# A change to a kernel

A Trainium2 kernel in Tile. Each change is traced through the code before it is run; then its result is given, and at the end why.

## The inputs

From the reference program:

~~~python
D_MODEL = 1024
BATCH = 1
SEQ = 256
DEPTH = 2
GRID_W = 64
CTX_LEN = 256
D_FF = 2816
N_MOD = 9
EPS = 1e-6
HY_C = 256
HY_GROUPS = 4
HY_ORDER = 2
HY_BANDS = 16
HY_EMB = 1 + 2 * HY_BANDS
HY_FFN = 64
HY_DECAY_TARGET = 1e-2
HY_FAST_PCT = 0.3
HY_SLOW_PCT = 1.5
HY_WINDOW_SHIFT = 0.05
SG_C = 256
SG_GROUPS = 4
SG_CHUNK = 128
MLA_HEADS = 8
MLA_NOPE = 64
MLA_ROPE = 32
MLA_V = 64
MLA_Q_RANK = 384
MLA_KV_RANK = 256
MLA_SCALE = (MLA_NOPE + MLA_ROPE) ** -0.5
ROPE_BASE = 10000.0
Q_BLOCK = 128
MIX_WIDTH = HY_C + SG_C + MLA_HEADS * MLA_V
OFF_SG = 3 * HY_C
OFF_Q = OFF_SG + 2 * SG_C
OFF_KV = OFF_Q + MLA_Q_RANK
OFF_KR = OFF_KV + MLA_KV_RANK
N_IN = OFF_KR + MLA_ROPE
kernel_name = "hybrid_hyena_sgu_mla_dit_trunk"
~~~

The reference program's inputs, by name, type and shape:

~~~text
x: float32 [1, 256, 1024]
c: float32 [1, 1024]
ctx: float32 [1, 256, 1024]
c_ctx: float32 [1024]
ada_w: float32 [2, 1024, 9216]
ada_b: float32 [2, 9216]
ffn1_wg: float32 [2, 1024, 2816]
ffn1_wu: float32 [2, 1024, 2816]
ffn1_wd: float32 [2, 2816, 1024]
w_in: float32 [2, 1024, 1952]
w_out: float32 [2, 1024, 1024]
hy_conv_w: float32 [2, 3, 768]
hy_conv_b: float32 [2, 768]
hy_w1: float32 [2, 33, 64]
hy_b1: float32 [2, 64]
hy_w2: float32 [2, 64, 64]
hy_b2: float32 [2, 64]
hy_w3: float32 [2, 64, 1024]
hy_freq: float32 [2, 2, 64]
hy_bias: float32 [2, 2, 256]
sg_ln_g: float32 [2, 256]
sg_ln_b: float32 [2, 256]
sg_w: float32 [2, 4, 128, 128]
sg_b: float32 [2, 4, 128]
mla_q_norm: float32 [2, 384]
mla_w_uq: float32 [2, 384, 768]
mla_kv_norm: float32 [2, 256]
mla_w_ukv: float32 [2, 256, 1024]
ffn2_wg: float32 [2, 1024, 2816]
ffn2_wu: float32 [2, 1024, 2816]
ffn2_wd: float32 [2, 2816, 1024]
final_norm: float32 [1024]
~~~

## The kernel

This version passes the check below. Parts that the changes do not touch are left out, as marked.

~~~python
import math
from contextlib import ExitStack
import numpy as np
import concourse.bass as bass
import concourse.tile as tile
from concourse import mybir
from concourse._compat import with_exitstack
F32 = mybir.dt.float32
F32R = mybir.dt.float32r
I32 = mybir.dt.int32
AF = mybir.ActivationFunctionType
ALU = mybir.AluOpType
AX = mybir.AxisListType
P = 128
D = 1024
KD = D // P
DEPTH = 2
# ... lines 18 to 24 left out
N_MOD = 9
# ... lines 26 to 38 left out
C_FW = C_ID + P
C_IV = C_FW + 512
C_TE = C_IV + 512
# ... lines 42 to 52 left out
F_END = F_KG + 2
# ... lines 54 to 72 left out
def tile_trunk(ctx: ExitStack, tc: tile.TileContext, xT, cT, ada_f, ada_w, w_up, w_dn, w_in, w_v, w_uq, w_ukv, w_out,
               cst, pp, fp, sgp, hyb, fnorm, out):
    nc = tc.nc
    V, A, G, PE = nc.vector, nc.scalar, nc.gpsimd, nc.tensor
    base = ctx.enter_context(tc.tile_pool(name="base", bufs=1))
    wp = ctx.enter_context(tc.tile_pool(name="wp", bufs=4))
    tp = ctx.enter_context(tc.tile_pool(name="tp", bufs=3))
    sm = ctx.enter_context(tc.tile_pool(name="sm", bufs=4))
    ps = ctx.enter_context(tc.tile_pool(name="ps", bufs=4, space=bass.MemoryType.PSUM))
    def bank(tag, bufs):
        return ps.tile([P, 512], F32, tag=tag, name=tag, bufs=bufs)
    def mm_bank():
        return bank("mm", 3)
    def dn_bank():
        return bank("dn", 2)
    def ms_bank():
        return bank("ms", 2)
    cw = base.tile([P, KD, 2], F32, name="cw")
    A.dma_start(out=cw, in_=cT)
    ppt = base.tile([P, DEPTH, F_END], F32, name="ppt")
    A.dma_start(out=ppt, in_=pp)
# ... lines 94 to 101 stand in the diff
    kre = base.tile([P, 2, 512], F32, name="kre")
    kim = base.tile([P, 2, 512], F32, name="kim")
    modv = [base.tile([P, N_MOD, 2, KD], F32, name=f"modv{l}") for l in range(DEPTH)]
    cc = base.tile([P, KD, 32], F32, name="cc")
    V.memset(cc, 0.0)
    pick = base.tile([P, 2, 32], F32, name="pick")
    V.memset(pick, 0.0)
# ... lines 109 to 124 stand in the diff
        raw = wp.tile([P, 1024], F32, tag="raw", name="raw", bufs=4)
# ... lines 126 to 141 stand in the diff
        t = sm.tile([P, 4], F32, tag="rt", name="rt")[:, :n]
        V.tensor_scalar(out=a, in0=srcs[0], scalar1=scale, scalar2=EPS, op0=ALU.mult, op1=ALU.add)
        for src in srcs[1:]:
            V.scalar_tensor_tensor(out=a, in0=src, scalar=scale, in1=a, op0=ALU.mult, op1=ALU.add)
        V.tensor_scalar(out=y.bitcast(I32), in0=a.bitcast(I32), scalar1=-0.5, scalar2=1597463007.0,
                        op0=ALU.mult, op1=ALU.add)
        for _ in range(3):
            V.scalar_tensor_tensor(out=t, in0=y, scalar=-0.5, in1=y, op0=ALU.mult, op1=ALU.mult)
# ... lines 150 to 158 stand in the diff
        return rsqrt([st[:, i * n:(i + 1) * n] for i in range(len(parts))], n, scale)
    def spread(col, n):
        bc = ms_bank()
        for j in range(n):
            PE.matmul(bc[:, j * P:(j + 1) * P], lhsT=col[:, j:j + 1].to_broadcast([P, P]), rhs=ident,
                      start=True, stop=True)
        return bc
    todo = [(l, m, k) for l in range(DEPTH) for m in (0, 1, 2, 3, 4, 7, 5, 6, 8) for k in range(KD)][2 * KD:]
    here, rows, sums = [], [], []
    def ada_load(tile_of):
        if todo:
            l, m, k = todo.pop(0)
            raw = tile_of()
            nc.sync.dma_start(out=raw, in_=ada_w[l, m, k])
            here.append((l, m, k, raw))
# ... lines 174 to 180 stand in the diff
                        V.tensor_scalar(out=sums[s], in0=raw, scalar1=cc[:, k, s:s + 1], scalar2=None, op0=ALU.mult)
                    else:
                        V.scalar_tensor_tensor(out=sums[s], in0=raw, scalar=cc[:, k, s:s + 1], in1=sums[s],
                                               op0=ALU.mult, op1=ALU.add)
            if k == KD - 1:
                p = bank("ad", 1)
                for s in range(2):
                    for q in range(4):
                        PE.matmul(p[32 * q:32 * q + 32, 0:256], lhsT=pick[:, s, :],
                                  rhs=sums[s][:, q * 256:(q + 1) * 256], start=(s == 0), stop=(s == 1))
                sums.clear()
                row = tp.tile([P, 256], F32, tag="arow", name="arow", bufs=2)
                A.copy(out=row, in_=p[:, :256])
                rows.append((l, m, row))
    def ada_flush():
        while rows:
            l, m, row = rows.pop(0)
            pt = ms_bank()
            for j in range(2):
                PE.transpose(pt[:, j * P:(j + 1) * P], row[:, j * P:(j + 1) * P], ident)
            src = pt[:, 0:256].rearrange("p (j q r) -> p j q r", j=2, q=4)
            for s in range(2):
                V.tensor_tensor(out=modv[l][:, m, s, :].rearrange("p (q j) -> p j q", j=2), in0=src[:, :, :, s],
# ... lines 204 to 224 stand in the diff
            for s in range(T // 256):
                c = slice(s * 256, (s + 1) * 256)
                A.activation(q[:, c], x[:, d, c], AF.Square)
            parts.append(q)
        else:
            sq = tp.tile([P, 512], F32, tag="t0", name="sq")
            A.activation(sq[:, :T], x[:, d, :T], AF.Square)
            eng.tensor_tensor(out=parts[0][:, :T], in0=parts[0][:, :T], in1=sq[:, :T], op=ALU.add)
    def norm(parts, T):
        with tc.manual_schedule(engines={DVE}):
            return spread(col_rstd(parts, T // P, 1.0 / D), T // P)
# ... lines 236 to 279 stand in the diff
            def step(k, which):
                c = slice(k * P, (k + 1) * P)
# ... lines 282 to 306 stand in the diff
        ps_ = [b() for b in banks]
        for (wh, wl), p, n in zip(ws, ps_, widths):
            for k in range(KD):
# ... lines 310 to 343 stand in the diff
            V.scalar_tensor_tensor(out=x[:, d, c], in0=psum[:, c], scalar=modv[l][:, m, s, d:d + 1], in1=x[:, d, c],
                                   op0=ALU.mult, op1=ALU.add)
    def ffn(l, f, T, h, nxt, steps, side=None):
        m0 = 6 * f
        with ExitStack() as es:
            fx = es.enter_context(tc.tile_pool(name=f"side{l}{f}", bufs=1, reuse_waits="tile"))
            fpool = es.enter_context(tc.tile_pool(name=f"ffn{l}{f}", bufs=1, reuse_waits="tile"))
            ah = fpool.tile([P, 8, 512], F32R, name="ah")
            al = fpool.tile([P, 8, 512], F32R, name="al")
            def tile_a():
                return fx.tile([P, 1024], F32, tag="araw", name="araw", bufs=3)
            def tile_s():
                return fx.tile([P, 1024], F32, tag="asum", name="asum", bufs=2)
# ... lines 357 to 402 stand in the diff
                ada_flush()
                for _ in range(min(n, left[0])):
                    while ahead[0] > 0 and len(here) < 3:
                        ada_load(tile_a)
# ... lines 407 to 413 stand in the diff
                        pass
                for i, m in enumerate(range(f0, f1)):
# ... lines 416 to 422 stand in the diff
                    V.tensor_tensor(out=a[:, :T], in0=sg[:, :T], in1=got[m, 1][:, :T], op=ALU.mult)
                    split(ah[:, i, :T], al[:, i, :T], a[:, :T])
# ... lines 425 to 430 stand in the diff
                n = f1 - f0
                for d in range(KD):
                    wh, wl = load_w(w_dn[l, f, d, :, f0 * P:f1 * P], n * P)
                    p = dn_bank()
                    for i in range(n):
                        c = slice(i * P, (i + 1) * P)
                        mm3(p[:, :T], (wh[:, c], wl[:, c]), (ah[:, i, :T], al[:, i, :T]), i == 0, i == n - 1)
                    slot(0 if end else 1)
                    residual(l, m0 + 2, d, T, p)
                    if end and h is not None:
                        if d == 0:
                            h.shifts()
                        h.ahead(d)
                    elif end:
                        squares(d, T, parts)
            assert left[0] == 0
            return h or parts
    def sine(o, p, b, f, a, n):
        V.tensor_scalar(out=a, in0=p, scalar1=b, scalar2=f, op0=ALU.add, op1=ALU.mult)
        V.tensor_scalar(out=n, in0=a, scalar1=1.0 / (2.0 * math.pi), scalar2=ROUND, op0=ALU.mult, op1=ALU.add)
        V.tensor_scalar(out=n, in0=n, scalar1=ROUND, scalar2=None, op0=ALU.subtract)
        for c in (TWO_PI_1, TWO_PI_2, TWO_PI_3):
            V.scalar_tensor_tensor(out=a, in0=n, scalar=-c, in1=a, op0=ALU.mult, op1=ALU.add)
        V.tensor_scalar(out=a, in0=a, scalar1=PI_IN, scalar2=-PI_IN, op0=ALU.min, op1=ALU.max)
        A.activation(o, a, AF.Sin)
    def filters(l, tile_of):
        small, w3, kt, work = tile_of(), tile_of(), tile_of(), tile_of()
        A.dma_start(out=small[0:64, 0:256], in_=cst[0:64, C_Z:C_END])
        A.dma_start(out=small[0:64, 256:256 + G_W3], in_=fp[l, :, 0:G_W3])
        A.dma_start(out=w3[0:64], in_=fp[l, :, G_W3:G_END])
        A.dma_start(out=kt, in_=cst[:, C_KT:C_Z])
        A.dma_start(out=work[0:1, 512:1024], in_=hyb[l])
# ... lines 463 to 477 left out
        hs = tile_of().rearrange("p (t c) -> p t c", t=2)
# ... lines 479 to 492 left out
        V.tensor_tensor(out=hs[0:1, 0, :], in0=hs[0:1, 0, :], in1=work[0:1, 512:1024], op=ALU.add)
        for dst, src, off, up in ((kre, hs, 0, 0), (kim, hd, 2 * P, 1)):
# ... lines 495 to 499 left out
            odd = tp.tile([P, 512], F32, tag="t0", name="odd")
            A.copy(out=odd, in_=pk[1])
            V.tensor_tensor(out=dst[:, 0, :], in0=odd, in1=pk[0], op=ALU.add)
            if up == 0:
                V.tensor_tensor(out=dst[:, 1, :], in0=pk[0], in1=odd, op=ALU.subtract)
            else:
                V.tensor_tensor(out=dst[:, 1, :], in0=odd, in1=pk[0], op=ALU.subtract)
            yield
    def mixing(l, mod, nxt):
        last = l == DEPTH - 1
        S = 1 if last else 2
        T = 256 * S
        NT = T // P
        with ExitStack() as es:
            pm = es.enter_context(tc.tile_pool(name=f"mix{l}", bufs=1, reuse_waits="tile"))
            z = pm.tile([P, 6, 512], F32, name="z")
            gu = pm.tile([P, 2, 512], F32, name="gu")
            ya = pm.tile([P, 4, 512], F32, name="ya")
            y = [z[:, 4], z[:, 5], gu[:, 0], gu[:, 1]] + [ya[:, i] for i in range(4)]
            qctx = ExitStack()
            pq = qctx.enter_context(tc.tile_pool(name=f"mixq{l}", bufs=1, reuse_waits="tile"))
            qh = pq.tile([P, 3, 512], F32R, name="qh")
            ql = pq.tile([P, 3, 512], F32R, name="ql")
            kh = pq.tile([P, 2, 512], F32R, name="kh")
            kl = pq.tile([P, 2, 512], F32R, name="kl")
            kr = pq.tile([P, 512], F32, name="kr")
            qt_ = pq.tile([P, C_KR - C_TE], F32, name="qt")
            tab = pq.tile([P, C_TE - C_FW], F32, name="tab")
            rkc = pq.tile([P, 4], F32, name="rkc")
            rqc = pq.tile([P, 4], F32, name="rqc")
            fwd = tab[:, 0:512].rearrange("p (e f) -> p e f", e=2)
            inv = tab[:, 512:1024].rearrange("p (e f n) -> p e f n", e=2, f=2)
            qtab = (qt_[:, 0:512], qt_[:, 512:1024])
# ... lines 533 to 539 stand in the diff
            rope = ph.tile([P, 2, 2, ROPE], F32, name="rope")
            def proj(i, n):
                return products([w_in[l, i]], [mm_bank], [n], hh, hl)[0]
            def gained(p, n, hi, lo, g, sq, first):
                A.activation(hi, p[:, :n], AF.Copy, scale=g)
                V.scalar_tensor_tensor(out=lo, in0=p[:, :n], scalar=g, in1=hi, op0=ALU.mult, op1=ALU.subtract)
                if first:
                    A.activation(sq[:, :n], p[:, :n], AF.Square)
                else:
                    t = tp.tile([P, 512], F32, tag="t0", name="gsq")
                    A.activation(t[:, :n], p[:, :n], AF.Square)
                    G.tensor_tensor(out=sq[:, :n], in0=sq[:, :n], in1=t[:, :n], op=ALU.add)
            first = mod.first([w_in[l, i] for i in range(3)], (512, 512, T))
            A.dma_start(out=rope, in_=cst[:, C_KR:C_KT].rearrange("p (b x r) -> p b x r", b=2, x=2))
            A.dma_start(out=sg, in_=sgp[l])
            A.dma_start(out=qt_, in_=cst[:, C_TE:C_KR])
            A.dma_start(out=tab, in_=cst[:, C_FW:C_TE])
            ksq = tp.tile([P, 512], F32, tag="ss0", name="ksq", bufs=1)
            for i in range(2):
                gained(first[i], 512, kh[:, i], kl[:, i], par[:, F_KG + i:F_KG + i + 1], ksq, i == 0)
            qsq = tp.tile([P, 512], F32, tag="ss7", name="qsq", bufs=1)
            for i in range(3):
                p = first[2] if i == 0 else proj(2 + i, T)
                gained(p, T, qh[:, i, :T], ql[:, i, :T], par[:, F_QG + i:F_QG + i + 1], qsq, i == 0)
            rk = col_rstd([ksq], 4, 1.0 / KV_RANK)
            V.tensor_copy(out=rkc, in_=rk)
            wv = [load_w(w_v[l, :, c0 * 288:c1 * 288], (c1 - c0) * 288) for c0, c1 in V_CUTS]
            mv = sm.tile([P, 4, 2], F32, tag="mv", name="mv")
            for tt in range(4):
                p = mm_bank()
# ... lines 570 to 581 left out
                if tt < 2:
                    rc, rs_ = tp.tile([P, 512], F32, tag="t0", name="rc"), tp.tile([P, 512], F32, tag="t1", name="rs")
                    src = p[:, 256:288].rearrange("p (a h d) -> p a h d", a=2, h=2)
# ... lines 585 to 595 left out
            rq = col_rstd([qsq], NT, 1.0 / Q_RANK)
            V.tensor_copy(out=rqc[:, :NT], in_=rq)
            rs = rsqrt([mv[:, :NT, 1]], NT, 1.0)
            for tt in range(NT):
                V.tensor_scalar(out=gv[:, tt], in0=gv[:, tt], scalar1=mv[:, tt, 0:1], scalar2=rs[:, tt:tt + 1],
                                op0=ALU.subtract, op1=ALU.mult)
                G.tensor_tensor(out=gv[:, tt], in0=gv[:, tt], in1=sg[:, S_G:S_G + 256], op=ALU.mult)
                G.tensor_tensor(out=gv[:, tt], in0=gv[:, tt], in1=sg[:, S_B:S_B + 256], op=ALU.add)
            def short(j):
                p = proj(5 + j, T)
                w = [par[:, F_CW + 3 * j + i:F_CW + 3 * j + i + 1] for i in range(3)]
                A.activation(z[:, j, :T], p[:, :T], AF.Identity, bias=par[:, F_CB + j:F_CB + j + 1], scale=w[1])
                p = p[:, :T].rearrange("p (s b t) -> p s b t", s=S, b=2)
                zj = z[:, j, :T].rearrange("p (s b t) -> p s b t", s=S, b=2)
                lo, hi = slice(0, 127), slice(1, 128)
                for b, (before, after) in enumerate(((0, 2), (2, 0))):
                    V.scalar_tensor_tensor(out=zj[:, :, b, hi], in0=p[:, :, b, lo], scalar=w[before],
                                           in1=zj[:, :, b, hi], op0=ALU.mult, op1=ALU.add)
                    V.scalar_tensor_tensor(out=zj[:, :, b, lo], in0=p[:, :, b, hi], scalar=w[after],
                                           in1=zj[:, :, b, lo], op0=ALU.mult, op1=ALU.add)
                    V.scalar_tensor_tensor(out=zj[:, :, b, 0:1], in0=p[:, :, 1 - b, 0:1], scalar=w[before],
                                           in1=zj[:, :, b, 0:1], op0=ALU.mult, op1=ALU.add)
            pt = ms_bank()
            for j in (4, 5, 0, 1, 2, 3):
                short(j)
                if j == 4:
                    for tt in range(4):
                        PE.transpose(pt[:, tt * P:(tt + 1) * P], krt[:, tt], ident)
                    A.copy(out=kr, in_=pt)
# ... lines 625 to 630 stand in the diff
                    for j in range(2):
                        g = 2 * i + j
                        PE.matmul(p[64 * j:64 * j + 64, tt * P:(tt + 1) * P], lhsT=gv[:, tt, g * 64:(g + 1) * 64],
                                  rhs=sg[:, S_W + (tt % 2) * 512 + g * P:S_W + (tt % 2) * 512 + (g + 1) * P],
                                  start=True, stop=True)
                t = tp.tile([P, 512], F32, tag="t0", name="sgt")
                bs = sg[:, S_BS + i * 256:S_BS + (i + 1) * 256]
                V.tensor_tensor(out=t[:, :T].rearrange("p (s q) -> p s q", s=S),
                                in0=p[:, :T].rearrange("p (s q) -> p s q", s=S),
                                in1=bs.unsqueeze(1).to_broadcast([P, S, 256]), op=ALU.add)
                G.tensor_tensor(out=gu[:, i, :T], in0=t[:, :T], in1=gu[:, i, :T], op=ALU.mult)
            hctx.close()
            mod.close()
            actx = ExitStack()
            pa = actx.enter_context(tc.tile_pool(name=f"mixa{l}", bufs=2, reuse_waits="tile"))
            vT = pa.tile([P, 2, 512], F32, name="vT", bufs=1)
            yre = pa.tile([P, 2, 512], F32, name="yre", bufs=1)
            yim = pa.tile([P, 2, 512], F32, name="yim", bufs=1)
            vv = pa.tile([P, 4, 512], F32, name="vv", bufs=1)
            def hyena(o):
                xe = []
                for c in range(2):
                    t = tp.tile([P, 512], F32, tag="t0", name="xeo")
                    xe.append(t[:, :T].rearrange("p (e s t) -> p e s t", e=2, s=S))
                    v = z[:, 4 + c, :T].rearrange("p (s b t) -> p s b t", s=S, b=2)
                    for e, op in enumerate((ALU.add, ALU.subtract)):
                        V.tensor_tensor(out=xe[c][:, e], in0=v[:, :, 0], in1=v[:, :, 1], op=op)
                for e in range(2):
                    pt = ms_bank()
# ... lines 660 to 675 left out
                        a = tp.tile([P, 512], F32, tag="t0", name="ya")[:, :T]
                        b = tp.tile([P, 512], F32, tag="t1", name="yb")[:, :T]
# ... lines 678 to 681 left out
                for c in range(2):
# ... lines 683 to 690 left out
                    t0 = tp.tile([P, 512], F32, tag="t0", name="yo")
                    t1 = tp.tile([P, 512], F32, tag="t1", name="yc")
# ... lines 693 to 699 left out
            def attention():
# ... lines 701 to 744 left out
                def turned(hp, s, e):
                    nk = keys(s)[1]
                    pT = pa.tile([P, 4, 256], F32, tag="pT", name="pT", bufs=4)
                    for qt, pr in enumerate(prs.pop((hp, s, e))):
                        pt = ms_bank()
# ... lines 750 to 778 left out
                for i, b in enumerate(blocks):
                    nxt = blocks[i + 2][0] if i + 2 < len(blocks) else None
                    if nxt is not None and nxt not in kas:
                        prepare(nxt)
                    if i + 1 < len(blocks):
                        scores(*blocks[i + 1])
                    if late is not None:
# ... lines 786 to 790 left out
                    yield
                values(*late)
            def both():
                for o in range(2):
                    yield from hyena(o)
            streams = [attention(), both()]
            while streams:
                for g in list(streams):
                    if next(g, "end") == "end":
                        streams.remove(g)
            actx.close()
            qctx.close()
            py = es.enter_context(tc.tile_pool(name=f"mixy{l}", bufs=1, reuse_waits="tile"))
            mod = Modulated(*nxt)
            mod.shifts()
            yh = py.tile([P, KD, 512], F32R, name="yh")
            yl = py.tile([P, KD, 512], F32R, name="yl")
# ... lines 808 to 813 stand in the diff
                for n, k in enumerate(order):
                    c = slice(k * P, (k + 1) * P)
                    for (wh, wl), p in zip(ws, pd):
                        mm3(p[:, :T], (wh[:, c], wl[:, c]), (yh[:, k, :T], yl[:, k, :T]), n == 0, n == KD - 1)
                for d, p in zip(ds, pd):
                    residual(l, 5, d, T, p)
                    mod.ahead(d)
            return mod
    h = ffn(0, 0, 512, None, (0, 3, 512), 48, lambda tile_of: filters(0, tile_of))
    A.dma_start(out=fnt, in_=fnorm)
    h = mixing(0, h, (0, 6, 512))
    h = ffn(0, 1, 512, h, (1, 0, 512), 40, lambda tile_of: filters(1, tile_of))
    h = ffn(1, 0, 512, h, (1, 3, 512), 40)
    h = mixing(1, h, (1, 6, 256))
    parts = ffn(1, 1, 256, h, None, 0)
    with tc.tile_pool(name="fin", bufs=1, reuse_waits="tile") as fi:
        xf = fi.tile([P, KD, 256], F32, name="xf")
        for k in range(KD):
            V.tensor_scalar(out=xf[:, k], in0=x[:, k, 0:256], scalar1=fnt[:, k:k + 1], scalar2=None, op0=ALU.mult)
        turned = {}
        for h in range(2):
            for t in range(2):
                pt = dn_bank() if h == 1 and t == 1 else mm_bank()
                for k in range(4):
                    PE.transpose(pt[:, k * P:(k + 1) * P], xf[:, 4 * h + k, t * P:(t + 1) * P], ident)
                turned[h, t] = pt
        r = col_rstd(parts, 2, 1.0 / D)
# ... lines 841 to 849 left out
def _constants():
# ... lines 851 to 856 left out
    for e, tab in enumerate((np.cos(ang), np.sin(ang))):
# ... lines 858 to 864 left out
    lo, hi = abs(math.log(1e-2) / 1.5), abs(math.log(1e-2) / 0.3)
# ... lines 866 to 876 left out
    an = np.stack([rows[:, None].astype(f4) * inv, cols[:, None].astype(f4) * inv], 0).astype(np.float64)
# ... lines 878 to 882 left out
    cos, sin = cos.reshape(ROPE, 512), sin.reshape(ROPE, 512)
    c[:, C_TE:C_TO] = SCALE * np.concatenate([np.ones((64, 512)), cos, sin])
    c[:, C_TO:C_KR] = SCALE * np.concatenate([cos, sin, np.ones((64, 512))])
    for b in range(2):
        k = slice(b * P, (b + 1) * P)
        c[:, C_KR + b * 64:C_KR + b * 64 + 64] = np.concatenate([cos[:, k].T, sin[:, k].T], 1)
    return c.astype(np.float32)
_SWAP = np.arange(ROPE).reshape(2, 2, ROPE // 4)[:, ::-1].reshape(-1)
def _tiles(w, m):
    k, n = w.shape[0] // P, w.shape[1] // m
    return np.ascontiguousarray(w.reshape(k, P, n, m).transpose(2, 1, 0, 3)).reshape(n, P, k * m)
def _layout(i):
    L = range(DEPTH)
    a = {k: np.asarray(v) for k, v in i.items()}
    o = {}
    xx = np.concatenate([a["x"][0][ORDER], a["ctx"][0][ORDER]], 0)
# ... lines 899 to 906 stand in the diff
    win, wv = [], []
    for l in L:
        w = a["w_in"][l]
        fm = np.concatenate([w[:, OFF_KV:OFF_KR], w[:, OFF_Q:OFF_KV], w[:, 0:OFF_SG + 256]], 1)
        win.append(_tiles(fm, P))
        wv.append(_tiles(np.concatenate([w[:, OFF_SG + 256:OFF_Q], w[:, OFF_KR:]], 1), 288)[0])
    o["w_in"] = np.stack(win)
    o["w_v"] = np.stack(wv)
    uq = []
    for l in L:
        w = a["mla_w_uq"][l].reshape(Q_RANK, HEADS, NOPE + ROPE)
# ... lines 918 to 922 left out
        uq.append(t.reshape(4, 2, P, 384).transpose(0, 2, 1, 3).reshape(4, P, 768))
    o["w_uq"] = np.stack(uq)
    ukv = []
    for l in L:
        w = a["mla_w_ukv"][l].reshape(KV_RANK, HEADS, 128)
        k = _tiles(w[:, :, :NOPE].reshape(KV_RANK, 512), P).transpose(1, 0, 2).reshape(P, 1024)
        v = _tiles(w[:, :, NOPE:].reshape(KV_RANK, 512), 512)[0]
        ukv.append(np.stack([k, v]))
    o["w_ukv"] = np.stack(ukv)
    o["w_out"] = np.stack([_tiles(a["w_out"][l], P) for l in L])
    o["cst"] = _constants()
    pp, fp, sgp = [], [], []
    for l in L:
# ... lines 936 to 946 left out
        ws = a["sg_w"][l].transpose(2, 0, 1)
# ... lines 948 to 976 left out
~~~

## The check

Each version is built for the chip and then run in the instruction-level simulator with its race detector on. The run must end, and the outputs must be finite and agree with the reference within bounds. A version can fail by a data race, a semaphore race, a deadlock, NaN or inf, wrong values, a read of memory that it has not written, or a refusal by the build. The simulator fills memory that was never written with NaN and refuses most reads of bytes that still belong to an earlier tile. Tile gives a tile its slot at its first write; tiles of one tag take their slots in the order in which the code first writes them, while other ready work may be reordered; a deadlock over slots is found when the kernel is built.

## Change 1, to the kernel above

~~~diff
--- before.py
+++ after.py
@@ -94,8 +94,6 @@
     ident = base.tile([P, P], F32, name="ident")
     A.dma_start(out=ident, in_=cst[:, C_ID:C_FW])
     x = base.tile([P, KD, 512], F32, name="x")
-    for k in range(0, KD, 2):
-        nc.sync.dma_start(out=x[:, k:k + 2, :], in_=xT[:, k:k + 2, :])
     fnt = base.tile([P, KD], F32, name="fnt")
     ones = base.tile([P, 1], F32, name="ones")
     V.memset(ones, 1.0)
@@ -109,16 +107,19 @@
     for s in range(2):
         V.memset(pick[:, s, s:s + 1], 1.0)
     A.activation(cc[:, :, 0:2], cw, AF.Silu)
+    fold = base.tile([P, 4], F32, name="fold")
+    two = ident.rearrange("p (a h r) -> p a h r", a=2, h=2)[:, :, :, 0:2]
+    V.tensor_tensor(out=fold.rearrange("p (h r) -> p h r", h=2), in0=two[:, 0], in1=two[:, 1], op=ALU.add)
     for l in range(DEPTH):
         for m in (1, 4, 7):
             V.tensor_scalar(out=ppt[:, l, m * 8:m * 8 + 8], in0=ppt[:, l, m * 8:m * 8 + 8], scalar1=1.0,
                             scalar2=None, op0=ALU.add)
     def split(hi, lo, src):
         return [A.copy(out=hi, in_=src).ins, V.tensor_tensor(out=lo, in0=src, in1=hi, op=ALU.subtract).ins]
-    behind = []
-    def queued():
+    behind, later = [], []
+    def queued(anchors):
         es = ExitStack()
-        for ins in behind:
+        for ins in anchors:
             es.enter_context(tc.issue_after(ins))
         return es
     def load_w(src, n):
@@ -126,16 +127,18 @@
         nc.sync.dma_start(out=raw[:, :n], in_=src)
         hi = wp.tile([P, 1024], F32R, tag="whi", name="whi")
         lo = wp.tile([P, 1024], F32R, tag="wlo", name="wlo")
-        with queued():
+        with queued(behind.pop(0) if len(behind) > 1 else behind[0] if behind else []):
             split(hi[:, :n], lo[:, :n], raw[:, :n])
         return hi, lo
-    DVE = mybir.EngineType.DVE
+    DVE, PE_, ACT, POOL = (getattr(mybir.EngineType, e) for e in ("DVE", "PE", "Activation", "Pool"))
     RIGHT = bass.opposite_side(tc.default_side)
     def mm3(o, w, a, first, last):
         (wh, wl), (ah, al) = w, a
         PE.matmul(o, lhsT=wh, rhs=ah, start=first, stop=False)
         PE.matmul(o, lhsT=wh, rhs=al, start=False, stop=False)
         PE.matmul(o, lhsT=wl, rhs=ah, start=False, stop=last)
+    def warm(func, src):
+        A.activation(sm.tile([P, 1], F32, tag="tab", name="tab"), src, func)
     def rsqrt(srcs, n, scale):
         a = sm.tile([P, 4], F32, tag="ra", name="ra")[:, :n]
         y = sm.tile([P, 4], F32, tag="ry", name="ry")[:, :n]
@@ -150,9 +153,11 @@
             V.tensor_tensor(out=t, in0=t, in1=a, op=ALU.mult)
             V.scalar_tensor_tensor(out=y, in0=t, scalar=1.5, in1=y, op0=ALU.add, op1=ALU.mult)
         return y
-    def col_rstd(parts, n, scale):
+    def col_rstd(parts, n, scale, between=None):
         st = ms_bank()
         for i, q in enumerate(parts):
+            if i > 0 and between is not None:
+                between()
             for j in range(n):
                 PE.matmul(st[:, i * n + j:i * n + j + 1], lhsT=q[:, j * P:(j + 1) * P], rhs=ones, start=True,
                           stop=True)
@@ -174,7 +179,7 @@
     def ada_sums(n, tile_of):
         for _ in range(n):
             l, m, k, raw = here.pop(0)
-            with queued():
+            with queued(later):
                 for s in range(2):
                     if k == 0:
                         sums.append(tile_of())
@@ -204,21 +209,20 @@
                                 in1=ppt[:, l, m * 8:m * 8 + 8].rearrange("p (q j) -> p j q", j=2), op=ALU.add)
             if m in (2, 8):
                 V.tensor_scalar(out=modv[l][:, m], in0=modv[l][:, m], scalar1=0.5, scalar2=None, op0=ALU.mult)
-    def ada_first(j, raws):
-        pa = bank("ad", 1)
-        for k in range(KD):
+    def ada_first(m, j, raws):
+        p = bank("ad", 1)
+        for k in range(0, KD, 2):
             for q in range(4):
-                c = (k % 2) * 512 + q * P
-                PE.matmul(pa[32 * q:32 * q + 32, 0:P], lhsT=cc[:, k, :], rhs=raws[k // 2][:, c:c + P],
-                          start=(k == 0), stop=(k == KD - 1))
+                c = (k % 4 + q // 2) * 256 + q % 2 * P
+                PE.matmul(p[32 * q:32 * q + 32, 0:P], lhsT=cc[:, k + q // 2, :], rhs=raws[k // 4][:, c:c + P],
+                          start=(k == 0), stop=(k == KD - 2))
         row = tp.tile([P, 256], F32, tag="arow", name="arow", bufs=2)
-        A.copy(out=row[:, :P], in_=pa[:, :P])
+        A.copy(out=row[:, :P], in_=p[:, :P])
+        yield
         pt = ms_bank()
-        PE.transpose(pt[:, :P], row[:, :P], ident)
-        src = pt[:, :P].rearrange("p (m h r) -> p m h r", m=2, h=2)
-        for s in range(2):
-            V.tensor_tensor(out=modv[0][:, 0:2, s, 2 * j:2 * j + 2], in0=src[:, :, :, s],
-                            in1=ppt[:, 0, 0:16].rearrange("p (m k) -> p m k", m=2)[:, :, 2 * j:2 * j + 2], op=ALU.add)
+        PE.matmul(pt[:, :4], lhsT=row[:, :P], rhs=fold, start=True, stop=True)
+        V.tensor_tensor(out=modv[0][:, m, :, 2 * j:2 * j + 2], in0=pt[:, :4].rearrange("p (h r) -> p r h", h=2),
+                        in1=ppt[:, 0, m * 8 + 2 * j:m * 8 + 2 * j + 2].unsqueeze(1).to_broadcast([P, 2, 2]), op=ALU.add)
     def squares(d, T, parts, eng=G):
         if d in (0, KD - 1):
             q = tp.tile([P, 512], F32, tag=f"ss{d}", name="ssum", bufs=1)
@@ -236,44 +240,63 @@
     def halves(T):
         return [slice(s * 256, (s + 1) * 256) for s in range(T // 256)]
     class Modulated:
-        def __init__(self, l, m, T):
-            self.l, self.m, self.T = l, m, T
+        def __init__(self, l, m, T, step=258):
+            self.l, self.m, self.T, self.step = l, m, T, step
             self.pool = ExitStack()
             pool = self.pool.enter_context(tc.tile_pool(name=f"h{l}{m}", bufs=1, reuse_waits="tile", side=RIGHT))
             self.hh = pool.tile([P, KD, 516], F32R, name="hh")
             self.hl = pool.tile([P, KD, 516], F32R, name="hl")
             self.parts = []
+            self.sh = pool.tile([P, KD, 2, 2], F32R, name="sh") if step == 256 else None
+            o = 0 if T == 512 else 258
+            self.high, self.low = self.hh[:, :, o:o + T], self.hl[:, :, o:o + T]
         def close(self):
             self.pool.close()
         def shifts(self):
             for s in range(self.T // 256):
-                c = slice(s * 258 + 256, s * 258 + 258)
+                c = slice(s * self.step + 256, s * self.step + 258)
                 src = modv[self.l][:, self.m, s, :].unsqueeze(2).to_broadcast([P, KD, 2])
                 A.copy(out=self.hh[:, :, c], in_=src)
                 V.tensor_tensor(out=self.hl[:, :, c], in0=src, in1=self.hh[:, :, c], op=ALU.subtract)
         def ahead(self, k):
             squares(k, self.T, self.parts)
+            self.ahead_high(k)
+            if k < KD - 1:
+                self.ahead_low(k)
+        def ahead_high(self, k):
             for s, c in enumerate(halves(self.T)):
-                o = slice(s * 258, s * 258 + 256)
-                g = modv[self.l][:, self.m + 1, s, k:k + 1]
-                A.activation(self.hh[:, k, o], x[:, k, c], AF.Copy, scale=g)
-                V.scalar_tensor_tensor(out=self.hl[:, k, o], in0=x[:, k, c], scalar=g, in1=self.hh[:, k, o],
+                A.activation(self.hh[:, k, s * self.step:s * self.step + 256], x[:, k, c], AF.Copy,
+                             scale=modv[self.l][:, self.m + 1, s, k:k + 1])
+        def ahead_low(self, k):
+            for s, c in enumerate(halves(self.T)):
+                o = slice(s * self.step, s * self.step + 256)
+                V.scalar_tensor_tensor(out=self.hl[:, k, o], in0=x[:, k, c],
+                                       scalar=modv[self.l][:, self.m + 1, s, k:k + 1], in1=self.hh[:, k, o],
                                        op0=ALU.mult, op1=ALU.subtract)
-        def full(self, bc, k):
-            t = tp.tile([P, 512], F32, tag="t0", name="nt")
-            for s, c in enumerate(halves(self.T)):
-                V.scalar_tensor_tensor(out=t[:, c], in0=x[:, k, c], scalar=modv[self.l][:, self.m + 1, s, k:k + 1],
-                                       in1=bc[:, c], op0=ALU.mult, op1=ALU.mult)
-            for s, c in enumerate(halves(self.T)):
-                b = modv[self.l][:, self.m, s, k:k + 1]
-                hi = A.activation(self.hh[:, k, c], t[:, c], AF.Identity, bias=b).ins
-                lo = V.scalar_tensor_tensor(out=self.hl[:, k, c], in0=t[:, c], scalar=b, in1=self.hh[:, k, c],
-                                            op0=ALU.add, op1=ALU.subtract).ins
-            if k == 3:
-                behind[:] = [hi, lo]
-        def first(self, srcs, widths):
+        def shift_parts(self, j):
+            c = slice(2 * j, 2 * j + 2)
+            split(self.sh[:, c, 0], self.sh[:, c, 1], modv[self.l][:, self.m, :, c].rearrange("p s k -> p k s"))
+        def full(self, b, bc, k, anchors):
+            T = self.T
+            ts = []
+            for i in range(2):
+                t = tp.tile([P, 512], F32, tag="t0", name="nt")
+                (V if k + i == 0 else G).tensor_tensor(out=t[:, :T], in0=x[:, k + i, :T], in1=(b if k + i == 0 else bc)[:, :T],
+                                                       op=ALU.mult)
+                ts.append(t)
+            for i, t in enumerate(ts):
+                for s, c in enumerate(halves(T)):
+                    g, h = (modv[self.l][:, self.m + j, s, k + i:k + i + 1] for j in (1, 0))
+                    if i == 0:
+                        A.activation(t[:, c], t[:, c], AF.Identity, bias=h, scale=g)
+                    else:
+                        V.tensor_scalar(out=t[:, c], in0=t[:, c], scalar1=g, scalar2=h, op0=ALU.mult, op1=ALU.add)
+            for i, t in enumerate(ts):
+                ins = split(self.high[:, k + i], self.low[:, k + i], t[:, :T])
+            anchors.append(ins)
+        def first(self, srcs, widths, wait=(12, 30)):
+            T = self.T
             bc = tp.tile([P, 512], F32, tag="ss7", name="bc", bufs=1)
-            A.copy(out=bc[:, :self.T], in_=norm(self.parts, self.T)[:, :self.T])
             ws = [load_w(src, 1024) for src in srcs]
             banks = iter((mm_bank, mm_bank, mm_bank, dn_bank, dn_bank, lambda: bank("ad", 1)))
             got = [(w, [next(banks)() for _ in halves(n)]) for w, n in zip(ws, widths)]
@@ -282,25 +305,47 @@
                 for part in range(3):
                     for (wh, wl), ps_ in which:
                         for s, p in enumerate(ps_):
-                            h = (self.hl if part == 2 else self.hh)[:, k, s * 258:(s + 1) * 258]
+                            h = (self.hl if part == 2 else self.hh)[:, k, s * self.step:(s + 1) * self.step]
                             PE.matmul(p[:, :258], lhsT=(wl if part == 1 else wh)[:, c], rhs=h,
                                       start=k == 0 and part == 0, stop=k == KD - 1 and part == 2)
-            for k in range(KD - 2):
-                step(k, got)
-            for g in got:
-                for k in (KD - 2, KD - 1):
-                    step(k, [g])
-            for k in range(KD):
-                self.full(bc, k)
-            outs = []
-            for (_, ps_), n in zip(got, widths):
+                            yield
+            def steps():
+                n = KD - 2 if T == 512 else 2
+                for k in range(n):
+                    yield from step(k, got)
+                for g in got:
+                    for k in range(n, KD):
+                        yield from step(k, [g])
+            mms = steps()
+            def go(n):
+                for _ in range(n):
+                    next(mms, None)
+            with tc.manual_schedule(engines={PE_, DVE}):
+                col = col_rstd(self.parts, T // P, 1.0 / D, lambda: go(wait[0]))
+                self.ahead_low(KD - 1)
+                go(wait[1])
+                b = spread(col, T // P)
+            A.copy(out=bc[:, :T], in_=b[:, :T])
+            with tc.manual_schedule(engines={PE_}):
+                go(1000)
+            outs, anchors = [], []
+            def end(i):
                 t = tp.tile([P, 512], F32, tag="t1", name="np")
                 b = sm.tile([P, 2], F32, tag="nb2", name="nb2")
-                for s, (p, c) in enumerate(zip(ps_, halves(n))):
+                for s, p in enumerate(got[i][1]):
                     A.copy(out=b[:, s:s + 1], in_=p[:, 256:257])
-                    V.tensor_tensor(out=t[:, c], in0=p[:, :256], in1=bc[:, c], op=ALU.mult)
+                for p, c in zip(got[i][1], halves(T)):
+                    ins = V.tensor_tensor(out=t[:, c], in0=p[:, :256], in1=bc[:, c], op=ALU.mult).ins
+                for s, c in enumerate(halves(widths[i])):
                     A.activation(t[:, c], t[:, c], AF.Identity, bias=b[:, s:s + 1])
                 outs.append(t)
+                later[:] = [ins]
+            with tc.manual_schedule(engines={DVE, ACT, POOL}):
+                for k in range(0, KD, 2):
+                    self.full(b, bc, k, anchors)
+                    for _ in range(((0, 0, 1, 3) if T == 256 else (0, 1, 1, 1))[k // 2]):
+                        end(len(outs))
+            behind[:] = [anchors[1], anchors[1], anchors[2]]
             return outs
     def products(srcs, banks, widths, hh, hl):
         ws = [load_w(src, 1024) for src in srcs]
@@ -310,34 +355,117 @@
                 c = slice(k * P, (k + 1) * P)
                 mm3(p[:, :n], (wh[:, c], wl[:, c]), (hh[:, k, :n], hl[:, k, :n]), k == 0, k == KD - 1)
         return ps_
-    def first_products(srcs, banks, widths, hh, hl, make):
-        ws = [load_w(src, 1024) for src in srcs]
-        ps_ = [b() for b in banks]
-        front, back = make
-        todo_ = list(zip(ws, ps_, widths))
-        def highs(k, which):
-            c = slice(k * P, (k + 1) * P)
-            for (wh, wl), p, n in which:
-                PE.matmul(p[:, :n], lhsT=wh[:, c], rhs=hh[:, k, :n], start=k == 0, stop=False)
-                PE.matmul(p[:, :n], lhsT=wl[:, c], rhs=hh[:, k, :n], start=False, stop=False)
-        def lows(k, which):
-            c = slice(k * P, (k + 1) * P)
-            for (wh, wl), p, n in which:
-                PE.matmul(p[:, :n], lhsT=wh[:, c], rhs=hl[:, k, :n], start=False, stop=k == KD - 1)
-        front(0)
-        for k in range(KD - 2):
-            front(k + 1)
-            highs(k, todo_)
-            back(k)
-            lows(k, todo_)
-        front(KD - 1)
-        back(KD - 2)
-        back(KD - 1)
-        for t in todo_:
-            for k in (KD - 2, KD - 1):
-                highs(k, [t])
-                lows(k, [t])
-        return ps_
+    def opening(h, tile_of, ah, al):
+        l, m, T = h.l, h.m, h.T
+        raws, rows_, ws = [], [], []
+        def load_x(j):
+            nc.sync.dma_start(out=x[:, 2 * j:2 * j + 2, :], in_=xT[:, 2 * j:2 * j + 2, :])
+        def load_ada(i, j):
+            raws.append([tile_of(i, j) for _ in range(2)])
+            for a, raw in enumerate(raws[-1]):
+                nc.sync.dma_start(out=raw, in_=ada_f[i, j, a])
+        def load(i):
+            raw = wp.tile([P, 1024], F32, tag="raw", name="raw", bufs=4)
+            nc.sync.dma_start(out=raw, in_=w_up[l, 0, i // 2, i % 2])
+            if i < 3:
+                hi = wp.tile([P, 1024], F32R, tag="whi", name="whi")
+                lo = wp.tile([P, 1024], F32R, tag="wlo", name="wlo")
+            else:
+                hi, lo = (t[:, 2 * i - 4:2 * i - 2].rearrange("p a b -> p (a b)") for t in (ah, al))
+            ws.append((hi, lo, raw))
+        load_x(0)
+        load_ada(0, 0)
+        for i in range(3):
+            load(i)
+        for j in range(1, 4):
+            load_x(j)
+            load_ada(0, j)
+        for j in range(4):
+            if j < 3:
+                load(3 + j)
+            load_ada(1, j)
+        def step(i, ks, p):
+            wh, wl, _ = ws[i]
+            for k in ks:
+                c = slice(k * P, (k + 1) * P)
+                mm3(p, (wh[:, c], wl[:, c]), (h.high[:, k], h.low[:, k]), k == 0, k == KD - 1)
+        with tc.manual_schedule(engines={PE_, DVE, ACT, POOL}):
+            for k in range(2):
+                squares(k, T, h.parts)
+            for _ in ada_first(1, 0, raws[0]):
+                pass
+            for k in range(2):
+                h.ahead_high(k)
+                h.ahead_low(k)
+                split(*ws[k])
+            split(*ws[2])
+            g1 = [mm_bank() for _ in range(3)]
+            for j in range(3):
+                step(0, (2 * j, 2 * j + 1), g1[0])
+                for k in (2 * j + 2, 2 * j + 3):
+                    squares(k, T, h.parts)
+                fin = ada_first(1, j + 1, raws[j + 1])
+                next(fin)
+                step(1, (2 * j,), g1[1])
+                next(fin, None)
+                step(1, (2 * j + 1,), g1[1])
+                step(2, (2 * j, 2 * j + 1), g1[2])
+                for k in (2 * j + 2, 2 * j + 3):
+                    h.ahead_high(k)
+                    h.ahead_low(k)
+            col = col_rstd(h.parts, T // P, 1.0 / D)
+            for i in range(3, 6):
+                split(*ws[i])
+            for i in range(3):
+                step(i, (6, 7), g1[i])
+            def shift():
+                for k in range(KD):
+                    c = slice(k * P, (k + 1) * P)
+                    for i in range(3):
+                        for part in range(2):
+                            PE.matmul(sh[:, 32 * i + 4 * k:32 * i + 4 * k + 4], lhsT=ws[i][part][:, c], rhs=h.sh[:, k].rearrange("p a s -> p (a s)"), start=part == 0,
+                                      stop=part == 1)
+                        yield
+            bc = tp.tile([P, 512], F32, tag="ss7", name="bc", bufs=1)
+            anchors, outs = [], []
+            fins = [ada_first(0, j, raws[4 + j]) for j in range(4)]
+            next(fins[0])
+            A.copy(out=bc, in_=spread(col, T // P))
+            next(fins[0], None)
+            next(fins[1])
+            h.full(bc, bc, 0, anchors)
+            for j in range(2):
+                next(fins[j + 1], None)
+                h.shift_parts(j)
+                next(fins[j + 2])
+            h.full(bc, bc, 2, anchors)
+            next(fins[2], None)
+            h.shift_parts(2)
+            sh = ms_bank()
+            share = shift()
+            g2 = [bk() for bk in (dn_bank, dn_bank, mm_bank)]
+            for j in range(4):
+                if j == 0:
+                    for p in g1:
+                        t = tp.tile([P, 512], F32, tag="t1", name="np")
+                        V.tensor_tensor(out=t, in0=p, in1=bc, op=ALU.mult)
+                        outs.append(t)
+                if j > 1:
+                    h.full(bc, bc, 2 * j, anchors)
+                for i in range(3):
+                    for k in (2 * j, 2 * j + 1):
+                        step(3 + i, (k,), g2[i])
+                        next(share, None)
+                if j == 0:
+                    next(fins[3], None)
+                    h.shift_parts(3)
+            r = sm.tile([P, 6], F32, tag="shs", name="shs", bufs=1)
+            later[:] = [V.tensor_reduce(out=r.rearrange("p (i s) -> p i s", s=2), in_=sh[:, 0:96].rearrange("p (i k s) -> p i s k", i=3, s=2), axis=AX.X, op=ALU.add).ins]
+            for i, t in enumerate(outs):
+                for s, c in enumerate(halves(T)):
+                    A.activation(t[:, c], t[:, c], AF.Identity, bias=r[:, 2 * i + s:2 * i + s + 1])
+        behind[:] = [anchors[2]]
+        return outs + g2
     def residual(l, m, d, T, psum):
         for s in range(T // 256):
             c = slice(s * 256, (s + 1) * 256)
@@ -357,46 +485,16 @@
             def tile_b():
                 return fx.tile([P, 1024], F32, tag="filt", name="filt", bufs=7)
             tiles = [(m, j) for m in range(MF) for j in range(2)]
+            calm = 2
             if h is None:
-                h = Modulated(l, m0, T)
-                hh, hl = h.hh, h.hl
-                first = [[tile_b() for _ in range(4)]]
-                for k, raw in enumerate(first[0]):
-                    nc.sync.dma_start(out=raw, in_=ada_f[0, k])
-                parts = []
-                for k in range(KD):
-                    squares(k, 512, parts, V)
-                bc = norm(parts, 512)
-                hs = {}
-                def front(k):
-                    if k % 2 == 0:
-                        j = k // 2
-                        if j < 3:
-                            first.append([t() for t in ([tile_a] * 3 + [tile_b], [tile_b] * 2 + [tile_s] * 2, [tile_b] * 4)[j]])
-                            for i, raw in enumerate(first[j + 1]):
-                                nc.sync.dma_start(out=raw, in_=ada_f[j + 1, i])
-                    if k == 0:
-                        ada_first(0, first[0])
-                    t = tp.tile([P, 512], F32, tag="t0", name="nt")
-                    g = tp.tile([P, 512], F32, tag="t1", name="nh")
-                    V.tensor_tensor(out=t, in0=x[:, k], in1=bc, op=ALU.mult)
-                    for s, c in enumerate(halves(T)):
-                        V.tensor_scalar(out=g[:, c], in0=t[:, c], scalar1=modv[l][:, m0 + 1, s, k:k + 1],
-                                        scalar2=modv[l][:, m0, s, k:k + 1], op0=ALU.mult, op1=ALU.add)
-                    hs[k] = g, A.copy(out=hh[:, k, :T], in_=g).ins
-                    if k % 2 == 1 and k < 7:
-                        ada_first(k // 2 + 1, first[k // 2 + 1])
-                def back(k):
-                    g, ins = hs.pop(k)
-                    low = V.tensor_tensor(out=hl[:, k, :T], in0=g, in1=hh[:, k, :T], op=ALU.subtract).ins
-                    if k == 3:
-                        behind[:] = [ins, low]
-                banks = [mm_bank, mm_bank, dn_bank, dn_bank]
-                got = dict(zip(tiles, first_products([w_up[l, f, m, j] for m, j in tiles[:4]], banks, [T] * 4, hh, hl,
-                                                     (front, back))))
+                h = Modulated(l, m0, T, 256)
+                hh, hl = h.high, h.low
+                got = dict(zip(tiles, opening(h, lambda i, j: (tile_b, tile_b, tile_b, tile_a, tile_s, tile_b, tile_b, tile_a)[4 * i + j](), ah, al)))
+                calm = 3
             else:
-                hh, hl = h.hh, h.hl
-                got = dict(zip(tiles, h.first([w_up[l, f, m, j] for m, j in tiles[:3]], [T] * 3)))
+                hh, hl = h.high, h.low
+                n = 3 if T == 512 else 4
+                got = dict(zip(tiles, h.first([w_up[l, f, m, j] for m, j in tiles[:n]], [T] * n)))
             gen = side(tile_b) if side is not None else iter(())
             left, ahead = [steps], [steps]
             def slot(n):
@@ -407,7 +505,8 @@
                         ahead[0] -= 1
                     ada_sums(1, tile_s)
                     left[0] -= 1
-                next(gen, None)
+                if n > 0 or calm == 2:
+                    next(gen, None)
             for ch, (f0, f1) in enumerate(CHUNKS):
                 if ch == len(CHUNKS) - 1:
                     for _ in gen:
@@ -416,7 +515,7 @@
                     for j in range(2):
                         if (m, j) not in got:
                             got[m, j] = products([w_up[l, f, m, j]], [mm_bank], [T], hh, hl)[0]
-                    slot(2)
+                    slot(2 if m >= calm else 0)
                     sg = tp.tile([P, 512], F32, tag="t0", name="sg")
                     a = tp.tile([P, 512], F32, tag="t1", name="a")
                     A.activation(sg[:, :T], got[m, 0][:, :T], AF.Silu)
@@ -425,6 +524,8 @@
                 ada_flush()
                 end = ch == len(CHUNKS) - 1
                 if end:
+                    if nxt is not None and nxt[1] == 3:
+                        warm(AF.Gelu, sg[:, 0:1])
                     h.close()
                     h = Modulated(*nxt) if nxt is not None else None
                     parts = []
@@ -533,7 +634,7 @@
             par = ppt[:, l]
             hctx = ExitStack()
             ph = hctx.enter_context(tc.tile_pool(name=f"mixh{l}", bufs=1, reuse_waits="tile"))
-            hh, hl = mod.hh, mod.hl
+            hh, hl = mod.high, mod.low
             sg = ph.tile([P, S_END], F32, name="sg")
             gv = ph.tile([P, 4, 256], F32, name="gv")
             krt = ph.tile([P, 4, P], F32, name="krt")
@@ -625,6 +726,7 @@
             for i in range(2):
                 p = proj(11 + i, T)
                 A.activation(gu[:, i, :T], p[:, :T], AF.Gelu)
+            warm(AF.Exp, gu[:, 1, 0:1])
             for i in range(2):
                 p = dn_bank()
                 for tt in range(NT):
@@ -808,6 +910,7 @@
             order = (2, 3, 0, 1, 4, 5, 6, 7)
             for k in order:
                 split(yh[:, k, :T], yl[:, k, :T], y[k][:, :T])
+            warm(AF.Silu, ya[:, 3, 0:1])
             for ds, banks in (((0, 1, 2), (mm_bank, mm_bank, dn_bank)),) + tuple(((d,), (mm_bank,)) for d in range(3, KD)):
                 ws = [load_w(w_out[l, d], 1024) for d in ds]
                 pd = [b() for b in banks]
@@ -899,8 +1002,8 @@
     o["xT"] = xx.T.reshape(KD, P, 512).transpose(1, 0, 2)
     o["cT"] = np.stack([a["c"][0], a["c_ctx"]]).reshape(2, KD, P).transpose(2, 1, 0)
     o["ada_w"] = a["ada_w"].reshape(DEPTH, KD, P, N_MOD, D).transpose(0, 3, 1, 2, 4)
-    o["ada_f"] = a["ada_w"][0, :, :2 * D].reshape(KD, P, 2, 4, 2, P).transpose(3, 0, 1, 2, 4, 5)
-    o["ada_f"] = o["ada_f"].reshape(4, 4, 2, P, 512).transpose(0, 1, 3, 2, 4).reshape(4, 4, P, 1024)
+    first = np.stack([a["ada_w"][0, :, m * D:(m + 1) * D] for m in (1, 0)])
+    o["ada_f"] = first.reshape(2, 2, 4, P, 4, 256).transpose(0, 4, 1, 3, 2, 5).reshape(2, 4, 2, P, 1024)
     o["w_up"] = np.stack([np.stack([np.stack([_tiles(a[f"ffn{f}_w{g}"][l], P) for g in "gu"], 1) for f in (1, 2)])
                           for l in L])
     o["w_dn"] = np.stack([np.stack([_tiles(a[f"ffn{f}_wd"][l], P) for f in (1, 2)]) for l in L])
~~~

### Trace

1. Hunks in order.
- x loads leave the head and move to `load_x`.
- New `fold` [P,4]; `queued(anchors)`; `behind` becomes a list of lists; `later`; three more engine names.
- `load_w` pops an anchor list. `warm` writes a [P,1] `tab` tile. `col_rstd` gains `between`.
- `ada_first(m, j, raws)` becomes a generator: bank `ad`, tag `arow`, bank `ms`.
- `Modulated` gains `step`, `sh` (128 B), `high`/`low`, split `ahead`, `shift_parts`, a paired `full` (two `t0`), and a `first` with interleaved matmuls and `end` (tag `t1`).
- `opening` replaces `first_products`: six weight tiles, three of them in `ah`/`al`; a shift bank.
- `ffn`: `calm`, and n = 4 for T = 256. Mixing reads `mod.high`; three `warm` calls. The `ada_f` layout changes.

2. `ada_f` and `ada_first`. The reshape is (m, a, kk, p, j, col), transposed to (m, j, a, p, kk, col), so `ada_f[i, j, a]` is [P,1024] and m is stacked (1, 0). Loads append raws 0..3 for i=0 and 4..7 for i=1, matching `ada_first(1, j, raws[j])` and `ada_first(0, j, raws[4 + j])`. For k=6, q=3: cc row 7, raws[1], column (2+1)*256+128 = 896, which is k-tile 7, second half. Correct. Rows 32q+r hold parity a=q//2, half h=q%2. `fold` sums ident columns a*64+h*32+r over a, so output column 2h+r adds the two parities. The other 30 rows per group are zero from the zero columns of `cc`. `modv` receives [P, r, h] at 2j+h. Correct.

3. PSUM bits there. Each 32-row quadrant starts at k=0 with `start` and accumulates to k=6. The Trainium skill's PSUM page makes the zero region bank × quadrant, so the four groups are independent.

4. Loads in `opening`. `raw` has 4 slots; `load(4)` needs `split(*ws[0])`, which comes after `ada_first(1, 0, ...)` and the `ahead` of k=0,1. Those need x 0:2 and raws[0], the first loads issued. `filt`: six tiles for i=0; raws[5] takes the seventh slot and raws[0][0]; raws[6] takes raws[0][1] and raws[1][0]. `araw`: two, then the third slot and raws[3][0]. All old readers belong to `ada_first(1, ...)`, ahead of any need for raws 4..7. No cycle.

5. The weights in `ah`/`al`: i=3,4,5 take 2:4, 4:6, 6:8 of 8, each [P,1024] flattened. Later `split(ah[:, i, :T], ...)` overwrites them, tracked as write-after-read on the same tile. Closed.

6. First group. `step(0, ...)` to `step(2, ...)` cover k=0..5 in the loop, then (6,7). `ahead_high`/`ahead_low` for k=6,7 run at j=2, after `next(fin, None)` has finished j+1=3. `full` then overwrites `high`, after those matmuls in code. With step 256 both halves fill 0:512 exactly, so no unwritten column is read.

7. Generators in the second half. fins[0] finishes before `full(0)`; fins[1] before `shift_parts(0)` and so before `full(2)`; fins[2] in j=1; the further `next(fins[2], None)` does nothing. fins[3] starts in j=1 and finishes in trip j=0 of the last loop, before `shift_parts(3)` and before `full(6)`. `share` yields 8*3 = 24 times and is called 4*6 = 24 times; trip j emits k=2j,2j+1, whose `sh` columns are written.

8. The shift bank. Group (i,k) writes four columns at 32i+4k: first `wh` with start, then `wl` accumulating. Does a later start destroy an earlier group? It clears bits only, not data, and each pair is adjacent in one PE-ordered stream. Columns 0..95 are all written. The reduce view (i=3, k=16, s=2) sums tile and hi/lo parts, giving W^T·shift. Correct bias for `outs`. `sh` holds one `ms` slot while fins[3] uses the other.

9. Banks: g1 holds three `mm`; g2 takes two `dn` and one `mm`. The last needs g1[0] free, and the `V.tensor_tensor(out=t, in0=p, in1=bc...)` lines precede `step(5, ...)`. `bc` reuses `ss7` after `col_rstd` has read the old tile. Fine.

10. `first`, T=512. `go(12)` emits k=0..3; total yields are 18+18=36, so `go(30)` finishes. k=7 low comes from `self.ahead_low(KD - 1)`, coded before `go(30)`. For T=256 with four weights: 6+6, then 12 for g0 and 18 for g1; k=7 is again after it. Middle columns 256:258 come from `shifts`. For T=256, `high` sits at 258:514, disjoint from 0:258 and inside 516.

11. `full` operands: k=0 on V reads `b` in PSUM with x in SBUF, one PSUM input. GpSimd reads `bc` and x, both SBUF. Two `t0` tiles live of three slots. Legal.

12. `end` counts: T=512 (0,1,1,1) = 3; T=256 (0,0,1,3) = 4. `t1` comes from `tp` with bufs=3 and no override in view. Does the fourth `np` deadlock? Its slot needs outs[0] released by `A.activation(sg[:, :T], got[m, 0][:, :T], AF.Silu)`, coded after the region. That Silu needs only outs[0], finished at k=4, and a `t0` slot, whose earlier writers all precede the last three ends. It does not depend on the fourth `np`. On ACT the region orders its own instructions; may an outside one go between? The design presumes so: `behind[:] = [anchors[1], anchors[1], anchors[2]]` queues outside splits behind middle instructions of this region, which would be pointless if the region excluded them. Other ready work may be reordered, so Silu can run first and free the slot. The following `a` tile is first written after the fourth `np`, using outs[1]'s slot after its own read. The region's exact rule is not shown, so this stays the main risk.

13. `outs` for T=512 in `ffn`: three `t1` full; `a` at m=0 waits only for Silu of outs[0]. Closed.

14. Step counts: `calm` = 3 removes one more m, leaving 2*19 = 38 plus eight per non-final chunk. With `ah` holding 8 tiles and 22 in all, at least three chunks exist: 54 ≥ 48, so the assert on `left` holds. `ada_w` total 144-16 = 128 = 48+40+40.

15. `load_w` with `behind`: empty gives no anchor; length one keeps it; three pops down to one. Anchors precede the queued instructions in code, so no backward edge. `later` likewise.

16. `warm` reads `sg`, `gu[:, 1]`, `ya[:, 3]`, all written before; its result is unread. `sh` and `fold` add about 144 B; no sum can be formed.

17. Weighing: arithmetic, indices, flags and lifetimes agree. The riskiest access is the fourth `t1` tile in `first` for T=256, closed by the early-ready Silu line provided outside work can enter the region. The forecast is a pass, with a slot deadlock as the main alternative.

Verdict before the run: it passes the check (chance of passing: 64 in 100).

### Result

The version passed the check.

## Why change 1 passed

A near version deadlocked:

~~~text
DeadlockException: Deadlock detected!
Tile nt_623 (needed by I-624, InstTensorTensor from kernel.py::284) is waiting for a slot of tag 't0' of pool 'tp' (bufs=3); all of that tag's slots are held by nt_573, nt_575, nt_621.
Tile araw_804 (needed by I-805, InstDMACopy from kernel.py::177) is waiting for a slot of tag 'araw' (without tag= or offset=, a tile's tag is its name) of pool 'side00' (bufs=3); all of that tag's slots are held by araw_794, araw_796, araw_798.
[cut]
~~~

From that version to this one (the hunks that bear on the fault; 2 others are left out):

~~~diff
--- before.py
+++ after.py
@@ -424,25 +424,27 @@
                     for i in range(3):
                         for part in range(2):
-                            PE.matmul(sv[:, i, :, :, k], lhsT=ws[i][part][:, c], rhs=h.sh[:, :, :, k], start=part == 0,
+                            PE.matmul(sh[:, 32 * i + 4 * k:32 * i + 4 * k + 4], lhsT=ws[i][part][:, c], rhs=h.sh[:, k].rearrange("p a s -> p (a s)"), start=part == 0,
                                       stop=part == 1)
                         yield
             bc = tp.tile([P, 512], F32, tag="ss7", name="bc", bufs=1)
-            for j in range(3):
-                fin = ada_first(0, j, raws[4 + j])
-                next(fin)
-                if j == 0:
-                    A.copy(out=bc, in_=spread(col, T // P))
-                next(fin, None)
+            anchors, outs = [], []
+            fins = [ada_first(0, j, raws[4 + j]) for j in range(4)]
+            next(fins[0])
+            A.copy(out=bc, in_=spread(col, T // P))
+            next(fins[0], None)
+            next(fins[1])
+            h.full(bc, bc, 0, anchors)
+            for j in range(2):
+                next(fins[j + 1], None)
                 h.shift_parts(j)
-            anchors, outs = [], []
-            h.full(bc, bc, 0, anchors)
-            fin = ada_first(0, 3, raws[7])
-            next(fin)
+                next(fins[j + 2])
+            h.full(bc, bc, 2, anchors)
+            next(fins[2], None)
+            h.shift_parts(2)
             sh = ms_bank()
-            sv = sh[:, 0:96].rearrange("p (i s a k) -> p i a s k", i=3, s=2, a=2)
             share = shift()
             g2 = [bk() for bk in (dn_bank, dn_bank, mm_bank)]
             for j in range(4):
-                if j == 2:
+                if j == 0:
                     for p in g1:
                         t = tp.tile([P, 512], F32, tag="t1", name="np")
@@ -456,9 +458,8 @@
                         next(share, None)
                 if j == 0:
-                    next(fin, None)
+                    next(fins[3], None)
                     h.shift_parts(3)
-                    h.full(bc, bc, 2, anchors)
             r = sm.tile([P, 6], F32, tag="shs", name="shs", bufs=1)
-            later[:] = [V.tensor_reduce(out=r, in_=sh[:, 0:96].rearrange("p (g k) -> p g k", k=2 * KD), axis=AX.X, op=ALU.add).ins]
+            later[:] = [V.tensor_reduce(out=r.rearrange("p (i s) -> p i s", s=2), in_=sh[:, 0:96].rearrange("p (i k s) -> p i s k", i=3, s=2), axis=AX.X, op=ALU.add).ins]
             for i, t in enumerate(outs):
                 for s, c in enumerate(halves(T)):
~~~

The build could most easily have stuck on the third bank of `g2`. `mm` has three bufs, `g1` holds all three, and `g2` asks for a fourth in `step(5, ...)`. What keeps this right is `if j == 0: for p in g1:`, whose `V.tensor_tensor(out=t, in0=p, in1=bc, op=ALU.mult)` stands before trip 0's steps and frees a bank.

The near version had `if j == 2:`. There, in trip 0, `step(5, ...)` waits for a `g1` bank. PE keeps code order, so the matmul in `next(fin, None)` waits behind it. That call's DVE add waits for the matmul, and `shift_parts(3)`, `full(2)` and the `g1` reads follow it on DVE. The wait closes on itself.

The ids fit. With consecutive ids, a pair in `full` takes 12, from nt_573 to 584. Trip 1's matmuls take 18 + 12 = 30, and the three `g1` products with their tiles take 6, which gives nt_621. So nt_573 and nt_575 are likely `full(2)`, stuck on DVE, while Pool runs on into `full(4)` and finds no slot for its second tile. araw_804 is likely a consequence.

The rule comes from the code: a slot's next owner must not stand, in a fixed engine order, ahead of work that the read that frees the slot waits for. Moving `full(2)` ahead of the loop is a second difference; the `j` move alone was not run.

On a chip. No chip run of this version is shown, and a pass in the simulator leaves that open.

The trace in hindsight. Step 9 decided it: it named the fourth `mm` bank and the line that frees it, though step 17 ranked another risk higher.

Step 4, "the `ahead` of k=0,1": `split(*ws[0])` follows k=0 only.

Step 10, "`go(12)` emits k=0..3; total yields are 18+18=36": `yield` stands inside the `s` loop, so with three weights of two banks each a k takes 18 and the total is 108+36 = 144. There `go(12)` stays within k=0, and `go(30)` ends at 42, six into k=2. For T=256, "6+6, then 12 for g0 and 18 for g1" is also wrong: `go(12)` is k=0 alone, and `go(30)` is 12 for k=1 and 18 for g0, which makes 42 of 96 with nothing of g1 alone.

Step 12, "using outs[1]'s slot after its own read": the instruction writing `a` is itself that read. `outs[2]`'s slot is likely (not run). Its reordering argument was a guess.

To carry over. When a manually scheduled block asks for a bank beyond its tag's bufs, find the read that frees one and check that no engine's fixed order puts it behind work needing that bank, following the wait across PE and DVE.
